# A change to a kernel

A Trainium2 kernel in raw Bass. Each change is traced through the code before it is run; then its result is given, and at the end why.

## The inputs

From the reference program:

~~~python
D_MODEL = 2048
BATCH = 1
SEQ = 512
DEPTH = 2
PLE_DIM = 256
HEAD_DIM = 128
NSA_HEADS = D_MODEL // 256
NSA_KV_GROUPS = 2
NSA_HPG = NSA_HEADS // NSA_KV_GROUPS
NSA_WIDTH = NSA_HEADS * HEAD_DIM
KV_W = NSA_KV_GROUPS * HEAD_DIM
CMP_LEN = 32
CMP_STRIDE = 16
SEL_BLOCK = 64
SEL_TOPK = 16
WINDOW = 512
Q_BLOCK = 128
HG_HEADS = D_MODEL // 256
HG_DK = 128
HG_DV = 128
HG_WIDTH = HG_HEADS * HG_DV
HG_CHUNK = 64
CONV_CH = D_MODEL
CONV_K = 31
N_EVEN = (DEPTH + 1) // 2
N_ODD = DEPTH // 2
DEEPNORM_ALPHA = (2.0 * DEPTH) ** 0.25
DEEPNORM_BETA = (8.0 * DEPTH) ** -0.25
LN_EPS = 1e-5
EVEN_SPLITS = (NSA_WIDTH, KV_W, KV_W, KV_W, KV_W, KV_W, KV_W, NSA_HEADS * 3, NSA_WIDTH,
               HG_HEADS * HG_DK, HG_HEADS * HG_DK, HG_WIDTH, HG_WIDTH)
EVEN_IN = sum(EVEN_SPLITS)
kernel_name = "hybrid_nsa_hgrn2_conformer_deepnorm"
_drawn_inputs = setup_inputs
def setup_inputs(seed: int = 0) -> dict:
    key = jax.random.key(seed)
    ks = jax.random.split(key, 24)
    def nrm(k, shape, scale):
        return jax.random.normal(k, shape, jnp.float32) * scale
    cw = CMP_LEN * HEAD_DIM
    return {
        'x': nrm(ks[0], (BATCH, SEQ, D_MODEL), 1.0),
        'p': nrm(ks[1], (DEPTH, BATCH, SEQ, PLE_DIM), 1.0),
        'ev_w_in': nrm(ks[2], (N_EVEN, D_MODEL, EVEN_IN), D_MODEL ** -0.5),
        'ev_cmp_pe_k': nrm(ks[3], (N_EVEN, CMP_LEN, HEAD_DIM), 0.1),
        'ev_cmp_w1_k': nrm(ks[4], (N_EVEN, cw, HEAD_DIM), cw ** -0.5),
        'ev_cmp_w2_k': nrm(ks[5], (N_EVEN, HEAD_DIM, HEAD_DIM), HEAD_DIM ** -0.5),
        'ev_cmp_pe_v': nrm(ks[6], (N_EVEN, CMP_LEN, HEAD_DIM), 0.1),
        'ev_cmp_w1_v': nrm(ks[7], (N_EVEN, cw, HEAD_DIM), cw ** -0.5),
        'ev_cmp_w2_v': nrm(ks[8], (N_EVEN, HEAD_DIM, HEAD_DIM), HEAD_DIM ** -0.5),
        'ev_hg_norm': 1.0 + nrm(ks[9], (N_EVEN, HG_WIDTH), 0.1),
        'hgrn_lb': nrm(ks[10], (N_EVEN, HG_HEADS * HG_DK), 1.0),
        'ev_w_out': nrm(ks[11], (N_EVEN, NSA_WIDTH + HG_WIDTH, D_MODEL),
                        (NSA_WIDTH + HG_WIDTH) ** -0.5 * DEEPNORM_BETA),
        'od_w_in': nrm(ks[12], (N_ODD, D_MODEL, 3 * CONV_CH), D_MODEL ** -0.5),
        'od_conv_w': nrm(ks[13], (N_ODD, CONV_K, CONV_CH), CONV_K ** -0.5),
        'od_conv_b': nrm(ks[14], (N_ODD, CONV_CH), 0.02),
        'od_ln_g': 1.0 + nrm(ks[15], (N_ODD, CONV_CH), 0.1),
        'od_ln_b': nrm(ks[16], (N_ODD, CONV_CH), 0.02),
        'od_w_out': nrm(ks[17], (N_ODD, CONV_CH, D_MODEL), CONV_CH ** -0.5 * DEEPNORM_BETA),
        'post_ln_g': 1.0 + nrm(ks[18], (DEPTH, D_MODEL), 0.1),
        'post_ln_b': nrm(ks[19], (DEPTH, D_MODEL), 0.02),
        'ple_w': nrm(ks[20], (DEPTH, PLE_DIM, D_MODEL), PLE_DIM ** -0.5),
        'ple_gate_w': nrm(ks[21], (DEPTH, D_MODEL, D_MODEL), D_MODEL ** -0.5),
    }
def setup_inputs(seed=0):
    import zlib
    import numpy as np
    out = dict(_drawn_inputs(seed))
    spreads = {}
    factors = {'ev_cmp_pe_k': 8.0,
     'ev_cmp_w1_k': 8.0,
     'ev_cmp_w2_k': 8.0,
     'ev_cmp_pe_v': 8.0,
     'ev_hg_norm': 4.736,
     'od_conv_b': 8.0,
     'od_ln_g': 3.973,
     'od_ln_b': 24.696}
    for name, (base, spread) in spreads.items():
        noise = np.random.default_rng([zlib.crc32(name.encode()), seed]).standard_normal(out[name].shape)
        drawn = base * np.exp(spread * noise) if base else spread * noise
        out[name] = __import__('jax').numpy.asarray(drawn.astype(out[name].dtype))
    for name, factor in factors.items():
        out[name] = (out[name] * factor).astype(out[name].dtype)
    return out
~~~

## The kernel

This version passes the check below. Parts that the changes do not touch are left out, as marked.

~~~python
import numpy as np
from contextlib import ExitStack
import concourse.bass as bass
from concourse import mybir
P = 128
T = 512
D = 2048
KC = D // P
NT = T // P
HEADS = 8
GROUPS = 2
HPG = HEADS // GROUPS
# ... lines 13 to 24 left out
GATE_ROWS = GATE_LOW + 3 * HEADS
W_KV = 0
W_HEAD = 13
W_PLE = ((61, 78), (143, 160))
W_OUT = (62, 144)
# ... lines 30 to 39 stand in the diff
COPIES = 8
HALF = P // 2
MASKS = P + len(HALVES) * HALF
C_LNG = 0
C_LNB = C_LNG + 32
# ... lines 45 to 58 left out
def constants():
# ... lines 60 to 70 left out
    masks[:, :P] = np.eye(P)
    s, u = np.arange(P)[:, None], np.arange(P)
    for e, half in enumerate(HALVES):
        second = u[u % (2 * half) >= half]
        masks[:, P + e * HALF:P + (e + 1) * HALF] = (s // (2 * half) == second // (2 * half)) & (s % (2 * half) < half)
# ... lines 76 to 82 stand in the diff
    def n(self, off=0):
        return self.var * self.mul + (self.base + off) if self.mul else self.base + off
    def half(self, off=0):
        return self.var * (self.mul // 2) + (self.base // 2 + off) if self.mul else self.base // 2 + off
    def plus(self, k):
        return Idx(self.base + k, self.mul, self.var)
    @property
    def slot(self):
        return self.base % 2
# ... lines 92 to 94 left out
def build(nc, xT, wall, w1, w2, pT, par_in, masks_in, out):
    F = mybir.dt.float32
    R = mybir.dt.float32r
# ... lines 98 to 101 left out
    x2_dram = nc.dram_tensor("x2_residual", [P, KC * T], F).ap()
    with ExitStack() as ctx:
        def sb(name, shape, dt=F):
            return ctx.enter_context(nc.sbuf_tensor(name, shape, dt))
        sems = {}
        def S(name):
            if name not in sems:
                sems[name] = ctx.enter_context(nc.semaphore(name))
            return sems[name]
        w_raw = sb("w_raw", [P, 2, D])
        w_hi = sb("w_hi", [P, 2, D], R)
        w_lo = sb("w_lo", [P, 2, D], R)
        a_hi = sb("a_hi", [P, KC, T], R)
        a_lo = sb("a_lo", [P, KC, T], R)
        Y = sb("Y", [P, KC * T])
        Z = sb("Z", [P, KC * T])
        tmp = sb("tmp", [P, 2688])
        par = sb("par", [P, NPAR])
        msk = sb("msk", [P, MASKS], U8)
        ones = sb("ones", [P, P])
        p_hi = sb("p_hi", [P, PLE_K, T], R)
        p_lo = sb("p_lo", [P, PLE_K, T], R)
        bias = sb("bias", [P, T + NT * NCMP])
        kcs = sb("kcs", [P, GROUPS, NCMP + T])
        ring_last = sb("ring_last", [P, T])
        ones_r = sb("ones_r", [P, P], R)
        sq_hi = sb("sq_hi", [P, T], R)
        sq_lo = sb("sq_lo", [P, T], R)
        vc4 = sb("vc4", [P, GROUPS, P])
        gates = sb("gates", [P, 3 * HEADS, NT])
        mx = sb("mx", [P, 12])
        nmx = sb("nmx", [P, 12])
        rsum = sb("rsum", [P, 12])
        rg = sb("rg", [P, 12])
        eglast = sb("eglast", [P, NT])
        stat = sb("stat", [P, 5 * NT])
        lb = sb("lb", [P, 4, HEADS])
        ident = par[:, C_ID:C_ID + P]
        def pcol(c, j):
            return par[:, ds(j + c, 1)] if not isinstance(j, int) else par[:, c + j:c + j + 1]
        def chunk(buf, j):
            return buf[:, ds(j * T, T)] if not isinstance(j, int) else buf[:, j * T:(j + 1) * T]
        kwT, vs, vw = [[Z[:, (2 * n + g) * T:(2 * n + g + 1) * T] for g in range(GROUPS)] for n in range(1, 4)]
        kcT = [kcs[:, g, 0:NCMP] for g in range(GROUPS)]
        ksT = [kcs[:, g, NCMP:NCMP + T] for g in range(GROUPS)]
        qp = Z[:, 0:NT * (P + HALF)].rearrange("p (c n) -> p c n", c=NT)
        qq, pair = qp[:, :, 0:P], qp[:, :, P:P + HALF]
        ZU = 8 * T
        prob = Z[:, ZU:ZU + 1280]
        qT = Z[:, ZU + 1280:ZU + 1792]
        ring = [Z[:, ZU + T * r:ZU + T * (r + 1)] for r in range(3)] + [ring_last[:, :]]
        kp = Z[:, ZU:ZU + T]
        probT = Z[:, ZU + 1792:ZU + 3072]
        viT = Z[:, ZU + 1792:ZU + 1792 + T]
        kpT = Z[:, ZU + 1792 + T:ZU + 1792 + 2 * T]
        gg = Z[:, ZU + 3072:ZU + 3584]
        vi = gg
        kk = Z[:, ZU + 3584:ZU + 4096]
        blk = [Z[:, ZU + n * CMP_LEN * HALF:ZU + (n + 1) * CMP_LEN * HALF].rearrange("p (l n) -> p l n", l=CMP_LEN) for n in range(2)]
# ... lines 161 to 179 left out
        ln_shift = diag_d = tmp[:, 2 * T:3 * T]
        ln_sqs = tmp[:, 3 * T:4 * T]
        UW = T + CONV_K - 1
        ln_sum = diag_r = tmp[:, 2 * UW + 2 * T:2 * UW + 3 * T]
# ... lines 184 to 186 left out
        c_sq = [Z[:, 12 * T:13 * T], Z[:, 13 * T:14 * T]]
        c_sqs = Z[:, 14 * T:15 * T]
        p_raw1 = Z[:, 14 * T:16 * T]
        POFF = (0, 128, 384, 768)
        TOFF = (0, 512, 1024, 896)
        def prob_of(ti):
            return prob[:, POFF[ti]:POFF[ti] + (ti + 1) * P]
        def pb(name):
            return ctx.enter_context(nc.psum_tensor(name, [P, T], F))
        G = [pb("G0"), pb("G1")]
# ... lines 197 to 202 stand in the diff
        SCORES = ((3, X[0], 0), (2, X[1], NCMP), (0, X[2], 288 + NCMP), (1, X[2], NCMP))
        CMP_SCORES = ((X[2], 288), (X[2], 0), (X[1], 0), (X[2], 448))
        def drained(g):
            return S(f"bank_free{g.slot}"), g.half(1)
        def frees(ins, g):
            ins.then_inc(S(f"bank_free{g.slot}"), 1)
        def landed(w):
            return S(f"w_landed{w.slot}"), w.half(1) * 16
        def after(name, n, steps):
            return S(name), steps + LN_COUNTS[name] * n
# ... lines 213 to 218 left out
        def before(w):
            return Idx(w.base - 6, w.mul, w.var)
        block = ctx.enter_context(nc.Block())
        @block.sync
        def _(sp):
            for q in range(4):
                at = slice(q * 4 * T, (q + 1) * 4 * T)
                sp.dma_start(w_raw[:, 0, quarter(q)], wall[0][:, quarter(q)]).then_inc(S(quarter_landed(0, q)), 16)
                sp.dma_start(Z[:, at], xT[:, at]).then_inc(S(f"x_landed{q}"), 16)
                sp.dma_start(w_raw[:, 1, quarter(q)], wall[1][:, quarter(q)]).then_inc(S(quarter_landed(1, q)), 16)
            sp.wait_ge(S("w_split"), 1)
            sp.dma_start(w_raw[:, 0, :], wall[2]).then_inc(S("w_landed0"), 16)
            with sp.Fori(0, (W_TILES - 3) // 2) as i:
                for k in range(2):
                    sp.wait_ge(S("w_split"), i * 2 + (k + 2))
                    sp.dma_start(w_raw[:, 1 - k, :], wall[ds(i * 2 + (k + 3), 1)].rearrange("a p n -> p (a n)")).then_inc(
                        S(f"w_landed{1 - k}"), 16)
        @block.gpsimd
        def _(pool):
# ... lines 238 to 243 left out
            pool.wait_ge(S("p_split"), 1)
            pool.dma_start(p_raw0[:, 0:MASKS], masks_in).then_inc(S("msk_landed"), 16)
            def residual(layer):
                for n in range(4):
                    pool.wait_ge(S(f"act_split{layer}"), 4 * (n + 1))
# ... lines 249 to 254 stand in the diff
                        S(f"x1_split{layer}"), 1)
            def store(layer):
                dst = (x2_dram, out)[layer]
                with pool.Fori(0, KC) as j:
                    pool.wait_ge(S(f"x_out{layer}"), j + 1)
                    pool.dma_start(chunk(dst, j), chunk(Y, j)).then_inc(S(f"stored{layer}"), 16)
# ... lines 261 to 265 left out
            def split(k, i=0):
                w = Idx(W_CONV + k, 0 if isinstance(i, int) else 10, i)
                pool.wait_ge(S("w_hi"), w.n(1))
                pool.wait_ge(S("w_split"), w.n())
                pool.tensor_tensor(w_lo[:, w.slot, :], w_raw[:, w.slot, :], w_hi[:, w.slot, :].bitcast(F),
                                   ALU.subtract).then_inc(S("w_split"), 1)
            def passed():
                pool.sem_inc(S("pool_passed"), 1)
            def sum_c(j):
# ... lines 275 to 277 left out
                pool.tensor_tensor(ln_sum, ln_sum, chunk(Y, j), ALU.add).then_inc(S("first_summed"), 1)
            def centre_c(c):
                pool.wait_ge(S("conv_done"), c + 2)
                passed()
                pool.tensor_tensor(chunk(Y, c), chunk(Y, c), c_shift, ALU.subtract).then_inc(S("centred"), 1)
# ... lines 283 to 285 left out
                pool.tensor_tensor(ln_sum, ln_sum, chunk(Y, c), ALU.add).then_inc(S("c_summed"), 1)
# ... lines 287 to 315 left out
        def _(pe):
            def mm(o, l, r, start=True, stop=True):
                return pe.matmul(o, l, r, start=start, stop=stop)
            def gemm(w, g):
                pe.wait_ge(S("w_split"), w.n(1))
                wait(pe, S(f"bank_free{g.slot}"), g.half())
                o = G[g.slot][:, :]
                for k in range(KC):
                    hi, lo = w_hi[:, w.slot, k * P:(k + 1) * P], w_lo[:, w.slot, k * P:(k + 1) * P]
# ... lines 325 to 328 left out
            def gate_gemm(w, g):
                pe.wait_ge(S("w_split"), w.n(1))
                pe.wait_ge(S(f"bank_free{g.slot}"), g.half())
                for half in range(2):
                    ts = slice(half * T // 2, (half + 1) * T // 2)
                    for k in range(KC):
                        both = w_hi[:, w.slot, k * P:(k + 1) * P]
                        mm(G[g.slot][:, ts], both, a_hi[:, k, ts], k == 0, False)
                        last = mm(G[g.slot][:, ts], both, a_lo[:, k, ts], False, k == KC - 1)
                last.then_inc(S("gemm_done"), 1)
            def gemm_pair(w, g, acts, between=None, quarters=False):
                for k in range(KC + LAG):
                    for n, kn in ((0, k), (1, k - LAG)):
# ... lines 342 to 344 left out
                        if quarters and kn % 4 == 0:
                            pe.wait_ge(*((S("quarter_split"), kn // 2 + n + 1) if kn < 12 else (S("w_split"), n + 1)))
                        elif kn == 0:
                            pe.wait_ge(S("w_split"), wn.n(1))
                            pe.wait_ge(S(f"bank_free{gn.slot}"), gn.half())
                        if n == 0:
                            pe.wait_ge(S(acts), k + 1)
                        o, at = G[gn.slot][:, :], slice(kn * P, (kn + 1) * P)
                        hi, lo = w_hi[:, wn.slot, at], w_lo[:, wn.slot, at]
# ... lines 354 to 358 left out
                    if between and k in between:
                        between[k]()
            def gemms(w, g, n):
                with pe.Fori(0, n // 2) as i:
                    for k in range(2):
                        gemm(Idx(w + k, 2, i), Idx(g + k, 2, i))
            def ple_pack(layer, u, cs=range(8)):
                w = Idx(W_PLE[layer][u])
                for c in cs:
# ... lines 368 to 376 stand in the diff
                        mm(o, hi, p_hi[:, k, :], k == 0, False)
                        mm(o, hi, p_lo[:, k, :], False, False)
                        last = mm(o, lo, p_hi[:, k, :], False, k == PLE_K - 1)
                    last.then_inc(S("gemm_done" if c == 7 else "ple_done"), 1)
            pe.wait_ge(S("ones_set"), 1)
            for _ in range(WARM_UP):
                mm(X[0][:, 0:P], ones[:, :], ones[:, :])
            gemm_pair(0, 0, "x_split", quarters=True)
            gemms(2, 2, 4)
            for n in range(2):
# ... lines 387 to 389 left out
                for l in range(CMP_LEN):
                    rows = slice(l % 2 * HALF, (l % 2 + 1) * HALF)
                    last = mm(X[n][rows, 0:P], blk[n][:, l, :], w1_sb[n][:, l * P:(l + 1) * P],
# ... lines 393 to 396 left out
            for n in range(2):
                mm(TB[n][:, 0:HALF], hidden[n], ident[:, 0:HALF], True, False)
                last = mm(TB[n][:, 0:HALF], hidden[n], ident[:, HALF:P], False, True)
# ... lines 400 to 403 left out
            mm(X[2][:, 0:GROUPS * NCMP], w2_sb[:, 0:P], gel_k)
            for g in range(GROUPS):
                last = mm(TB[2][:, g * P:(g + 1) * P], gel_v[:, g * P:(g + 1) * P], w2_sb[:, P:2 * P])
            last.then_inc(S("cmp_done"), 1)
            gemm(Idx(8), Idx(8))
            for n in range(4):
# ... lines 410 to 415 left out
                for m in range(NT):
                    at = slice(m * P, (m + 1) * P)
                    last = pe.transpose(TB[n % 2][:, at], vT2[:, (n % 2) * T + m * P:(n % 2) * T + (m + 1) * P], ident)
# ... lines 419 to 431 left out
            def turn_probs(cmp_too, sem):
                if cmp_too:
                    pe.transpose(TB[2][:, 256:384], probc, ident)
# ... lines 435 to 445 left out
            def level(h, l):
                pe.wait_ge(S("level_ready"), h * LEVELS + l + 1)
                for c in range(NT):
# ... lines 449 to 455 left out
                    half = HALVES[e]
# ... lines 457 to 477 left out
            def square_sums(h):
                pe.wait_ge(S("sq_split"), h)
                mm(X[1][:, :], ones_r[:, :], sq_hi[:, :], True, False)
                mm(X[1][:, :], ones_r[:, :], sq_lo[:, :], False, True).then_inc(S("ms_done"), 1)
# ... lines 482 to 559 left out
            def shift(sem, n):
                pe.wait_ge(sem, n)
                mm(X[0][:, :], ones[:, :], ln_sum).then_inc(S("shift_done"), 1)
            def token_mean(n):
                pe.wait_ge(*after("shift_ready", n, 1))
                pe.wait_ge(*after("c_summed", n, KC))
                to_tokens(X[0], ln_sum).then_inc(S("mean_sum"), 1)
            def token_var(n, sqs):
                pe.wait_ge(*after("sq_summed", n, KC))
                to_tokens(TB[2], sqs).then_inc(S("var_sum"), 1)
            def spread_mean(n, diag):
                pe.wait_ge(*after("diag_d", n, 1))
                mm(X[1][:, :], ones[:, :], diag).then_inc(S("mean_spread"), 1)
            def spread_dev(n):
                pe.wait_ge(*after("diag_r", n, 1))
                mm(X[2][:, :], ones[:, :], diag_r).then_inc(S("dev_spread"), 1)
# ... lines 576 to 610 left out
        def _(act):
            f = act.activation
            def split(w):
                act.wait_ge(*landed(w))
                if w.mul or w.base >= 2:
                    act.wait_ge(S("gemm_done"), w.n(-1))
                f(w_hi[:, w.slot, :], w_raw[:, w.slot, :], ACT.Copy).then_inc(S("w_hi"), 1)
            def high(j, sem):
                f(a_hi[:, j, :], chunk(Y, j), ACT.Copy).then_inc(S(sem), 1)
            def split_quarter(n, q):
                act.wait_ge(S(quarter_landed(n, q)), 16)
                f(w_hi[:, n, quarter(q)], w_raw[:, n, quarter(q)], ACT.Copy).then_inc(S("w_hi" if q == 3 else "quarter_hi"), 1)
            for q in range(4):
                split_quarter(0, q)
                act.wait_ge(S(f"x_landed{q}"), 16)
                for k in range(4 * q, 4 * q + 4):
                    f(a_hi[:, k, :], chunk(Z, k), ACT.Copy).then_inc(S("x_hi"), 1)
                split_quarter(1, q)
            for i in range(1, 13):
                split(Idx(i + 1))
                t = Idx(i - 1)
                if i == 2:
                    act.wait_ge(S("p0_landed"), 16)
                    f(p_hi[:, :, :].rearrange("p k t -> p (k t)"), p_raw0, ACT.Copy).then_inc(S("p_hi"), 1)
                if i == 3:
                    act.wait_ge(S("lb_step"), 1)
                    f(lb[:, 0, :], lb[:, 0, :], ACT.Exp).then_inc(S("lb_exp"), 1)
# ... lines 638 to 646 left out
                if i == 6:
                    act.wait_ge(S("cmp_hidden"), 2)
                    for n in range(2):
                        f(hidden[n], X[n][:, 0:P], ACT.Copy).then_inc(S("hidden_copied"), 1)
                if i == 7:
                    act.wait_ge(S("hidden_summed"), 1)
                    f(gel_k, TB[0][:, 0:GROUPS * NCMP], ACT.Gelu_apprx_tanh).then_inc(S("gelu_done"), 1)
# ... lines 654 to 658 left out
            def prev_hz(h, hz):
                act.wait_ge(S("gemm_done"), hz.n(1))
                f(sg, G[hz.slot][:, :], ACT.Sigmoid).then_inc(S("sg_hz"), 1)
                act.wait_ge(S("vi_turned"), h)
                act.wait_ge(S("decay_q"), h)
                f(vi, TB[0][:, :], ACT.Copy).then_inc(S("vi_ready"), 1)
            def prev_square(h):
                act.wait_ge(S("o_done"), h)
                f(sq_h, TB[0][:, :], ACT.Square).then_inc(S("sq_ready"), 1)
                f(osb, TB[0][:, :], ACT.Copy).then_inc(S("o_copied"), 1)
                act.wait_ge(S("sq_ready"), h)
                f(sq_hi[:, :], sq_h, ACT.Copy).then_inc(S("sq_hi"), 1)
            def prev_rms(h):
                act.wait_ge(S("ms_ready"), h)
                f(rst_h, rst_h, ACT.Ln).then_inc(S("rms_log"), 1)
                act.wait_ge(S("rms_log"), h)
                f(rst_h, rst_h, ACT.Exp, scale=-0.5).then_inc(S("rms_inv"), 1)
            def head(h, first=False):
# ... lines 677 to 681 left out
                def decay(e):
                    act.wait_ge(S("gap"), h * 13 + 2 * e + 3)
                    buf = ring[e % 4] if e >= 0 else pair
                    f(buf, buf, ACT.Exp).then_inc(S("decay"), 1)
# ... lines 686 to 695 left out
                frees(f(qT, G[w[0].slot][:, :], ACT.Copy, scale=P ** -0.5), w[0])
                if first:
                    act.wait_ge(S("gates_turned"), 1)
                    f(gates[:, :, :], TB[2][:, 256:256 + 24 * NT].rearrange("p (t b) -> p b t", t=NT), ACT.Sigmoid).then_inc(
# ... lines 700 to 706 left out
                f(sg, G[w[1].slot][:, :], ACT.Sigmoid).then_inc(S("sg_nz"), 1)
# ... lines 708 to 711 left out
                for ti in range(NT):
                    f(probc31[:, ti, :], probc31[:, ti, :], ACT.Exp, bias=nmx[:, 4 + ti:5 + ti],
# ... lines 714 to 717 left out
                f(kk, G[w[2].slot][:, :], ACT.Sigmoid, scale=-1.0).then_inc(S("sg_not"), 1)
                frees(f(sg, G[w[2].slot][:, :], ACT.Sigmoid), w[2])
                act.wait_ge(S("turned_s"), h + 1)
                f(probT[:, 0:T], TB[0][:, :], ACT.Copy).then_inc(S("probT_a"), 1)
# ... lines 722 to 724 left out
                f(gg, sg, ACT.Ln).then_inc(S("logf"), 1)
                split(w[5])
                act.wait_ge(S("turned_w"), h + 1)
                f(probT[:, 0:T], TB[0][:, :], ACT.Copy).then_inc(S("probT_a"), 1)
                act.wait_ge(S("gemm_done"), w[3].n(1))
                act.wait_ge(S("logf"), h + 1)
                f(sg, G[w[3].slot][:, :], ACT.Sigmoid).then_inc(S("sg_hq"), 1)
# ... lines 732 to 738 left out
                frees(f(viT, G[w[4].slot][:, :], ACT.Copy), w[4])
                if not first:
                    act.wait_ge(S("y_hgrn"), h)
                f(qg, gg, ACT.Exp).then_inc(S("decay_q"), 1)
                act.wait_ge(S("gap_k"), h + 1)
                f(kpT[:, 0:3 * P], kpT[:, 0:3 * P], ACT.Exp).then_inc(S("decay_k"), 1)
# ... lines 745 to 747 left out
            with act.Fori(1, HEADS) as h:
                head(h)
            def ple_out(layer, u, c):
                g = Idx(G_PLE[layer][u] + c)
                if c == 7:
# ... lines 753 to 759 stand in the diff
                ple_out(0, 0, c)
                high(c, "act_hi0")
            split(Idx(W_OUT[0] + 1))
            prev_square(HEADS)
            for c in range(8, KC - 1):
                high(c, "act_hi0")
            def square(n, c, dst, used):
                act.wait_ge(*after("centred", n, c + 1))
# ... lines 768 to 779 stand in the diff
                    prev_rms(HEADS)
                    act.wait_ge(S("y_hgrn"), HEADS)
                    high(KC - 1, "act_hi0")
                n_ln = 2 * layer
                with act.Fori(0, KC // 4) as i:
                    for k in range(2):
                        split(Idx(w + 2 + k, 2, i))
                split(Idx(w + 10))
                for c in range(3):
                    square(n_ln, c, ln_sq[c % 2], 1 if c == 2 else None)
                with act.Fori(0, 3) as i:
                    for k in range(2):
                        split(Idx(w + 11 + k, 2, i))
                        for n in range(2):
                            c = 3 + 2 * k + n
                            square(n_ln, i * 4 + c, ln_sq[c % 2], i * 4 + (c - 1))
                split(Idx(w + 17))
# ... lines 797 to 803 stand in the diff
                for c in range(2, 5):
                    ple_out(layer, 1, c)
                for j in range(KC):
                    act.wait_ge(*after("normed", n_ln, j + 1))
                    f(chunk(Y, j), chunk(Y, j), ACT.Identity, scale=pcol(C_LNG + KC * layer, j),
                      bias=pcol(C_LNB + KC * layer, j)).then_inc(S("x1_ready"), 1)
                    if j >= 4:
# ... lines 811 to 820 stand in the diff
                    frees(f(ln_sq[g.slot], G[g.slot][:, :], ACT.Sigmoid), g)
                w, g = W_GATE[layer], G_GATE[layer]
                for j in range(2):
                    split(Idx(w + j + 2))
                    gate(Idx(w + j), Idx(g + j), 0)
# ... lines 826 to 829 left out
                gate_end = W_GATE[layer] + KC
# ... lines 831 to 846 left out
            f(p_hi[:, :, :].rearrange("p k t -> p (k t)"), p_raw1, ACT.Copy).then_inc(S("p_hi"), 1)
            def c_tile(k, i=0):
                mul = 0 if isinstance(i, int) else 10
                return Idx(W_CONV + k, mul, i), Idx(G_CONV + k, mul, i)
            def silu_z(k, j, i=0):
                w, g = c_tile(k, i)
                act.wait_ge(S("gemm_done"), w.n(1))
                frees(f(chunk(Z, j), G[g.slot][:, :], ACT.Silu), g)
            def gate_b(k, a, i):
# ... lines 856 to 858 left out
                frees(f(conv_sg, G[g.slot][:, :], ACT.Sigmoid), g)
# ... lines 860 to 869 left out
                conv_slots(i, False)
            act.wait_ge(*after("shift_done", 1, 1))
            f(c_shift, X[0][:, :], ACT.Copy, scale=1.0 / (C_FIRST * P)).then_inc(S("shift_ready"), 1)
            act.wait_ge(S("p_split"), 2)
            with act.Fori(2, 4) as i:
                conv_slots(i, True)
            split(Idx(W_CONV + 42))
# ... lines 877 to 883 stand in the diff
                split(Idx(W_CONV + 44 + q))
                if q == 2:
                    act.wait_ge(*after("var_sum", 1, 1))
                silu_z(42 + q, 10 + q)
                for j in range(4 * q, 4 * q + 4):
                    act.wait_ge(*after("normed", 1, j + 1))
                    f(chunk(Y, j), chunk(Y, j), ACT.Silu, scale=pcol(C_CG, j), bias=pcol(C_CB, j)).then_inc(S("silu_c"), 1)
# ... lines 891 to 894 left out
            for c in range(KC):
                if c < 8:
                    act.wait_ge(S("gated"), c + 1)
                    ple_out(1, 0, c)
# ... lines 899 to 904 left out
        def _(dve):
            tt, ts, stt = dve.tensor_tensor, dve.tensor_scalar, dve.scalar_tensor_tensor
            def split(w):
                dve.wait_ge(S("w_hi"), w.n(1))
                tt(w_lo[:, w.slot, :], w_raw[:, w.slot, :], w_hi[:, w.slot, :].bitcast(F), ALU.subtract).then_inc(S("w_split"), 1)
            def low(j, src, hi_sem, sem, n=None):
                dve.wait_ge(S(hi_sem), j + 1)
                tt(a_lo[:, j, :], src, a_hi[:, j, :].bitcast(F), ALU.subtract).then_inc(S(sem), 1)
            def p_low(raw, n):
                dve.wait_ge(S("p_hi"), n)
                tt(p_lo[:, :, :].rearrange("p k t -> p (k t)"), raw,
                   p_hi[:, :, :].rearrange("p k t -> p (k t)").bitcast(F), ALU.subtract).then_inc(S("p_split"), 1)
# ... lines 917 to 921 left out
            def value_tile(n):
                dve.wait_ge(S("v_turned"), n + 1)
                dve.tensor_copy((vs + vw)[n], TB[n % 2][:, :]).then_inc(S("v_ready"), 1)
            dve.memset(ones[:, :], 1.0).then_inc(S("ones_set"), 1)
            dve.wait_ge(S("ones_set"), 1)
            dve.tensor_copy(ones_r[:, :], ones[:, :]).then_inc(S("ones_set"), 1)
            dve.memset(gel_v, 0.0).then_inc(S("pads_set"), 1)
            dve.memset(probc, 0.0).then_inc(S("pads_set"), 1)
            def split_quarter(n, q):
                dve.wait_ge(*((S("w_hi"), n + 1) if q == 3 else (S("quarter_hi"), 2 * q + n + 1)))
                tt(w_lo[:, n, quarter(q)], w_raw[:, n, quarter(q)], w_hi[:, n, quarter(q)].bitcast(F), ALU.subtract).then_inc(
                    S("w_split" if q == 3 else "quarter_split"), 1)
            for q in range(4):
                split_quarter(0, q)
                for k in range(4 * q, 4 * q + 4):
                    low(k, chunk(Z, k), "x_hi", "x_split")
                split_quarter(1, q)
            def split_gates(w):
                dve.wait_ge(S("w_hi"), w.n(1))
                lows = [b[:, w.slot, :].rearrange("p (k c) -> p k c", k=KC)[:, :, GATE_LOW:GATE_ROWS] for b in (w_hi, w_raw)]
                tt(lows[0], lows[1], lows[0].bitcast(F), ALU.subtract).then_inc(S("w_split"), 1)
            for i in range(1, 13):
# ... lines 944 to 948 left out
                if i == 2:
                    p_low(p_raw0, 1)
                    raw = par[:, C_LBRAW:C_LBRAW + HEADS]
                    tt(lb[:, 0, :], raw, raw, ALU.subtract).then_inc(S("lb_step"), 1)
# ... lines 953 to 966 left out
                if i == 5:
# ... lines 968 to 970 left out
                    dve.reciprocal(lb[:, 1, :], lb[:, 0, :]).then_inc(S("lb_step"), 1)
# ... lines 972 to 974 left out
                    tt(lb[:, 2, :], lb[:, 1, :], lb[:, 1, :], ALU.subtract).then_inc(S("lb_step"), 1)
                    dve.wait_ge(S("lb_step"), 4)
                    ts(lb[:, 3, :], lb[:, 2, :], -1.0, 1.0, ALU.mult, ALU.add).then_inc(S("lb_step"), 1)
                if i == 8:
                    dve.wait_ge(S("cmp_done"), 1)
                    dve.tensor_copy(kcs[:, :, 0:NCMP], X[2][:, 0:GROUPS * NCMP].rearrange("p (g n) -> p g n", g=GROUPS)).then_inc(
                        S("cmp_ready"), 1)
                    dve.tensor_copy(vc4[:, :, :].rearrange("p g d -> p (g d)"), TB[2][:, 0:GROUPS * P]).then_inc(S("cmp_ready"), 1)
                if 10 <= i:
                    value_tile(i - 10)
            def prev_hz(h, hz):
                dve.wait_ge(S("kp_turned"), h)
                dve.tensor_copy(kp[:, 0:3 * P], TB[1][:, 0:3 * P]).then_inc(S("kp_ready"), 1)
                dve.wait_ge(S("sg_hz"), h)
                frees(tt(hz_s, G[hz.slot][:, :], sg, ALU.mult), hz)
            def prev_state(h):
                dve.wait_ge(S("sums_done"), h)
                dve.tensor_copy(state[:, 0:P], TB[2][:, 0:P]).then_inc(S("state_step"), 1)
                dve.wait_ge(S("state_step"), h * 2 - 1)
                stt(state[:, P:2 * P], state[:, 0:P], eglast[:, 1:2], TB[2][:, P:2 * P], op0=ALU.mult, op1=ALU.add).then_inc(
# ... lines 995 to 998 left out
            def split_square(h):
                dve.wait_ge(S("sq_hi"), h)
                tt(sq_lo[:, :], sq_h, sq_hi[:, :].bitcast(F), ALU.subtract).then_inc(S("sq_split"), 1)
            def prev_ms(h):
                dve.wait_ge(S("ms_done"), h)
                ts(rst_h, X[1][:, :], 1.0 / P, EPS, ALU.mult, ALU.add).then_inc(S("ms_ready"), 1)
            def prev_y(h):
# ... lines 1006 to 1008 left out
                stt(chunk(Y, h + (HEADS - 1)), osb, pcol(C_NORM - 1, h), hz_s, op0=ALU.mult, op1=ALU.mult).then_inc(S("y_hgrn"), 1)
            def head(h, first=False):
# ... lines 1011 to 1018 left out
                def normalise(branch_cols, n_exps, n_norms):
                    lo, hi = branch_cols[0][0], branch_cols[-1][0] + 4
                    dve.wait_ge(S("exps"), h * 12 + n_exps)
                    dve.reciprocal(rg[:, lo:hi], rsum[:, lo:hi]).then_inc(S("norms"), 1)
# ... lines 1023 to 1033 left out
                def gap_pair():
                    g = tiled(gg, 2)
                    tt(pair, g[:, :, :, 1], g[:, :, :, 0], ALU.subtract).then_inc(S("gap"), 1)
# ... lines 1037 to 1039 left out
                def gap(e):
# ... lines 1041 to 1043 left out
                    tt(r1, ref, g1, ALU.subtract).then_inc(S("gap"), 1)
                    tt(r2, g2, ref, ALU.subtract).then_inc(S("gap"), 1)
# ... lines 1046 to 1063 left out
                def take_level(l):
# ... lines 1065 to 1067 left out
                    half = HALVES[l - 1]
# ... lines 1069 to 1079 left out
                if first:
                    dve.wait_ge(S("gates_step"), 1)
                    gc = gates[:, :, :].rearrange("p (h b) t -> p h b t", b=3)[:, :, 0, 0]
                    ts(gc, gc, pcol(C_SEEN, 0), None, ALU.mult).then_inc(S("gates_step"), 1)
# ... lines 1084 to 1087 left out
                ts(bias[:, 0:T], par[:, C_DIST:C_DIST + T], slope, None, ALU.mult).then_inc(S("bias_ready"), 1)
                ts(bias[:, T:], par[:, C_DISTC:C_DISTC + NT * NCMP], slope, None, ALU.mult).then_inc(S("bias_ready"), 1)
# ... lines 1090 to 1099 left out
                ts(nmx[:, 0:8], mx[:, 0:8], -1.0, None, ALU.mult).then_inc(S("neg_max"), 1)
                normalise(((0, 1), (4, 0)), 8, 1)
                for ti in range(NT):
                    ts(prob_of(ti), prob_of(ti), rg[:, ti:ti + 1], None, ALU.mult).then_inc(S("probs"), 1)
# ... lines 1104 to 1108 left out
                ts(nmx[:, 8:12], mx[:, 8:12], -1.0, None, ALU.mult).then_inc(S("neg_max"), 1)
# ... lines 1110 to 1112 left out
                ts(sg, sg, omlb, lbh, ALU.mult, ALU.add).then_inc(S("f_step"), 1)
                dve.wait_ge(S("f_step"), h + 1)
                ts(sg, sg, LN_FLOOR, None, ALU.max).then_inc(S("f_ready"), 1)
                ts(kk, kk, omlb, None, ALU.mult).then_inc(S("k_ready"), 1)
                dve.tensor_copy(probT[:, T:2 * T], TB[1][:, :]).then_inc(S("probT_v"), 1)
                dve.tensor_copy(probT[:, 2 * T:2 * T + 256], TB[2][:, 0:256]).then_inc(S("probT_v"), 1)
# ... lines 1119 to 1123 left out
                for ti in range(NT):
                    ts(prob_of(ti), prob_of(ti), rg[:, 8 + ti:9 + ti], None, ALU.mult).then_inc(S("probs"), 1)
                dve.wait_ge(S("logf"), h + 1)
                for c in range(NT):
                    at = gg[:, c * P:(c + 1) * P]
                    dve.tensor_tensor_scan(at, ones[:, :], at, 0.0, ALU.mult, ALU.add).then_inc(S("scan"), 1)
                split(w[5])
                dve.wait_ge(S("turned_w"), h + 1)
                dve.tensor_copy(probT[:, T:2 * T], TB[1][:, :]).then_inc(S("probT_v"), 1)
                dve.tensor_copy(probT[:, 2 * T:2 * T + 256], TB[2][:, 0:256]).then_inc(S("probT_v"), 1)
# ... lines 1134 to 1140 left out
                frees(tt(qq, *[b.rearrange("p (c n) -> p c n", c=NT) for b in (G[w[3].slot][:, :], sg)], ALU.mult), w[3])
# ... lines 1142 to 1150 left out
                tt(chunk(Y, h), O[:, :], nz_s, ALU.mult).then_inc(S("y_attn"), 1)
                g3 = gg[:, 0:3 * P].rearrange("p (c t) -> p c t", c=NT - 1)
                tt(kpT[:, 0:3 * P].rearrange("p (c t) -> p c t", c=NT - 1), g3[:, :, P - 1:P].broadcast_to([P, NT - 1, P]), g3,
                   ALU.subtract).then_inc(S("gap_k"), 1)
# ... lines 1155 to 1177 left out
            for c in range(4):
                low(c, chunk(Y, c), "act_hi0", "act_split0")
            prev_state(HEADS)
            for c in range(4, 8):
                low(c, chunk(Y, c), "act_hi0", "act_split0")
            split(Idx(W_OUT[0] + 1))
            split_square(HEADS)
            for c in range(8, KC - 1):
                low(c, chunk(Y, c), "act_hi0", "act_split0")
            def centre(n, c):
                tt(chunk(Y, c), chunk(Y, c), c_shift if n == 1 else ln_shift, ALU.subtract).then_inc(S("centred"), 1)
            def add_last(n, c, sqs, sq):
                dve.wait_ge(*after("centred", n, c + 1))
                dve.wait_ge(*after("c_summed", n, c))
                tt(ln_sum, ln_sum, chunk(Y, c), ALU.add).then_inc(S("c_summed"), 1)
# ... lines 1193 to 1199 stand in the diff
                              src.unsqueeze(2).broadcast_to([P, NT, P]), ALU.mult)
                step = S("ln_step")
                dve.wait_ge(*after("mean_sum", n, 1))
                ts(mean, X[0][:, 0:NT], 1.0 / D, None, ALU.mult).then_inc(step, 1)
                dve.wait_ge(*after("ln_step", n, 1))
                stt(off, mean, -1.0, mean, op0=ALU.mult, op1=ALU.mult).then_inc(step, 1)
                dve.wait_ge(*after("ln_step", n, 2))
                ts(off, off, EPS, None, ALU.add).then_inc(step, 1)
                dve.wait_ge(*after("ln_step", n, 3))
# ... lines 1209 to 1217 stand in the diff
                dve.wait_ge(*after("var", n, 1))
                tt(rr, rr, var, ALU.mult).then_inc(step, 1)
                dve.wait_ge(*after("ln_step", n, 5))
                stt(dev, rr, 1.5, dev, op0=ALU.add, op1=ALU.mult).then_inc(step, 1)
                dve.wait_ge(*after("ln_step", n, 6))
                spread(diag_r, dev).then_inc(S("diag_r"), 1)
            def minus_mean(j):
                tt(chunk(Y, j), chunk(Y, j), X[1][:, :], ALU.subtract).then_inc(S("less_mean"), 1)
            def over_deviation(n, j):
                dve.wait_ge(*after("less_mean", n, j + 1))
                tt(chunk(Y, j), chunk(Y, j), X[2][:, :], ALU.mult).then_inc(S("normed"), 1)
            def second_part(layer):
                w, g = W_OUT[layer], G_OUT[layer]
                n_ln = 2 * layer
                def out_chunk(w, g, j):
                    dve.wait_ge(S("gemm_done"), w.n(1))
                    frees(stt(chunk(Y, j), chunk(Y, j), ALPHA, G[g.slot][:, :], op0=ALU.mult, op1=ALU.add), g)
                if layer == 0:
                    prev_ms(HEADS)
                    prev_y(HEADS)
                    low(KC - 1, chunk(Y, KC - 1), "act_hi0", "act_split0")
                dve.memset(ln_sum, 0.0).then_inc(S("sums_set"), 1)
                dve.wait_ge(*after("sums_set", n_ln, 1))
                for n in range(4):
                    dve.wait_ge(S(f"res_landed{layer}_{n}"), 16)
                with dve.Fori(0, KC // 4) as i:
                    for k in range(2):
# ... lines 1245 to 1247 left out
                        if k:
                            dve.wait_ge(*after("half_summed", n_ln, i * 2 + 1))
                        tt(ln_sum, ln_sum, chunk(Y, i * 2 + k), ALU.add).then_inc(S("half_summed"), 1)
                def centre_all(cs, slot, others):
                    for c in cs:
                        tt(chunk(Y, c), chunk(Y, c), ln_shift, ALU.subtract).then_inc(S("centred"), 1)
                    for n, c in enumerate(cs):
                        dve.wait_ge(*after("centred", n_ln, c + 1))
                        if others or n:
                            dve.wait_ge(*after("c_summed", n_ln, c))
                        tt(ln_sum, ln_sum, chunk(Y, c), ALU.add).then_inc(S("c_summed"), 1)
                    for n, c in enumerate(cs):
                        dve.wait_ge(*after("squared", n_ln, c + 1))
                        if others or n:
                            dve.wait_ge(*after("sq_summed", n_ln, c))
# ... lines 1263 to 1265 left out
                dve.wait_ge(*after("shift_done", n_ln, 1))
                ts(ln_shift, X[0][:, :], 2.0 / D, None, ALU.mult).then_inc(S("shift_ready"), 1)
                dve.memset(ln_sum, 0.0).then_inc(S("sums_set"), 1)
                dve.memset(ln_sqs, 0.0).then_inc(S("sums_set"), 1)
                dve.wait_ge(*after("shift_ready", n_ln, 1))
                dve.wait_ge(*after("sums_set", n_ln, 3))
# ... lines 1272 to 1274 left out
                        split(Idx(w + 11 + k, 2, i))
                        out_chunk(Idx(w + 9 + k, 2, i), Idx(g + 9 + k, 2, i), i * 2 + (9 + k))
                        dve.wait_ge(*drained(Idx(g + 9 + k, 2, i)))
                        centre_all([i * 4 + (3 + 2 * k), i * 4 + (4 + 2 * k)], 1, True)
                out_chunk(Idx(w + 15), Idx(g + 15), KC - 1)
# ... lines 1280 to 1286 stand in the diff
                dve.wait_ge(*after("dev_spread", n_ln, 1))
                for j in range(KC):
                    over_deviation(n_ln, j)
                    if j + 3 < KC:
                        minus_mean(j + 3)
                    if j == 9:
                        split(Idx(w + 18))
                def gate(g, j, n_gate):
                    dve.wait_ge(*drained(g))
                    tt(ln_sq[g.slot], ln_sq[g.slot], chunk(Z, j), ALU.mult).then_inc(S("ple_gated"), 1)
                    dve.wait_ge(S("ple_gated"), n_gate)
                    tt(chunk(Y, j), chunk(Y, j), ln_sq[g.slot], ALU.add).then_inc(S(f"x_out{layer}"), 1)
                w, g = W_GATE[layer], G_GATE[layer]
                with dve.Fori(0, KC // 2 - 1) as i:
                    for k in range(2):
# ... lines 1302 to 1306 left out
                if layer == 0:
                    for j in range(3):
                        low(j, chunk(Y, j), "x2_hi", "x2_split")
                gate(Idx(g + KC - 1), KC - 1, layer * KC + KC)
            second_part(0)
            for j in range(3, KC):
                low(j, chunk(Y, j), "x2_hi", "x2_split")
# ... lines 1314 to 1323 left out
            EVEN, ODD = TB[0][:, :], TB[1][:, :]
            def conv(j, k, i, u):
                w, g = Idx(W_CONV + k, 10, i), Idx(G_CONV + k, 10, i)
                dve.wait_ge(S("gemm_done"), w.n(1))
                dve.wait_ge(*drained(Idx(g.base - 1, 10, i)))
                frees(tt(U[u][:, CONV_K - 1:UW], G[g.slot][:, :], conv_sg, ALU.mult), g)
                dve.wait_ge(*drained(g))
                for n in range(CONV_K):
                    src, acc = U[u][:, n:n + T], (EVEN, ODD)[n % 2]
                    cw = par[:, ds(j * CONV_K + (C_CW + n), 1)]
                    if n == 0:
                        dve.wait_ge(S("conv_done"), j + 1)
                        ts(acc, src, cw, pcol(C_CBIAS, j), ALU.mult, ALU.add).then_inc(S("tap"), 1)
                    elif n == 1:
                        ts(acc, src, cw, None, ALU.mult).then_inc(S("tap"), 1)
# ... lines 1339 to 1342 left out
                dve.tensor_copy(chunk(Y, j), ODD).then_inc(S("odd_copied"), 1)
                dve.wait_ge(S("odd_copied"), j + 1)
                tt(chunk(Y, j), chunk(Y, j), EVEN, ALU.add).then_inc(S("conv_done"), 1)
# ... lines 1346 to 1357 left out
            def gate_c(j):
                dve.wait_ge(S("silu_c"), j + 1)
                if j >= 12:
                    dve.wait_ge(*drained(Idx(G_CONV + 32 + j)))
                tt(chunk(Y, j), chunk(Y, j), chunk(Z, j), ALU.mult).then_inc(S("gated"), 1)
            dve.wait_ge(*after("mean_spread", 1, 1))
            minus_mean(0)
            dve.wait_ge(*after("dev_spread", 1, 1))
# ... lines 1366 to 1373 left out
            dve.wait_ge(S("w_split"), W_OUT[1])
# ... lines 1375 to 1438 left out
~~~

## The check

Each version is built for the chip and then run in the instruction-level simulator with its race detector on. The run must end, and the outputs must be finite and agree with the reference within bounds. A version can fail by a data race, a semaphore race, a deadlock, NaN or inf, wrong values, a read of memory that it has not written, or a refusal by the build. The simulator fills memory that was never written with NaN and refuses most reads of bytes that still belong to an earlier tile.

## Change 1, to the kernel above

~~~diff
--- before.py
+++ after.py
@@ -30,10 +30,11 @@
 W_GATE = (79, 161)
 W_CONV = 95
 W_TILES = 177
-G_PLE = ((61, 85), (157, 181))
-G_OUT = (69, 165)
-G_GATE = (93, 189)
-G_CONV = 109
+G_PLE = ((61, 85), (154, 178))
+G_OUT = (69, 162)
+G_GATE = (90, 183)
+G_CONV = 106
+LATE = 5
 LEVEL_ROWS = (64, 96, 128, 128, 128, 128)
 HALVES = (64, 32, 16, 8, 4, 2, 1)
 LEVELS = 7
@@ -76,7 +77,7 @@
     return cols, masks
 LN_COUNTS = dict(
     half_summed=4, shift_done=1, shift_ready=1, sums_set=3, centred=16, c_summed=16, squared=16, sq_summed=16, mean_sum=1,
-    var_sum=1, ln_step=6, var=1, ln_log=1, ln_guess=1, diag_d=1, diag_r=1, mean_spread=1, dev_spread=1, less_mean=16, normed=16)
+    var_sum=1, ln_step=6, var=1, ln_guess=1, diag_d=1, diag_r=1, mean_spread=1, dev_spread=1, less_mean=16, normed=16)
 class Idx:
     def __init__(self, base, mul=0, var=0):
         self.base, self.mul, self.var = base, mul, var
@@ -197,6 +198,7 @@
         X = [pb("X0"), pb("X1"), pb("X2")]
         TB = [pb("T0"), pb("T1"), pb("T2")]
         O = X[0]
+        LATE_BANKS = (TB[0], TB[1], X[0])
         NEAR_BANKS = (X[1], TB[2])
         LEVEL_AT = (None, (X[2], 0), (X[2], 256), (X[0], 0), (X[0], 256), (X[1], 0), (X[1], 256))
         LEVEL_BANK_DONE = (1, 3, 3, 5, 5, 7, 7)
@@ -249,6 +251,11 @@
                     src = (xT, x2_dram)[layer][:, n * 4 * T:(n + 1) * 4 * T]
                     pool.dma_start(Y[:, n * 4 * T:(n + 1) * 4 * T], src).then_inc(S(f"res_landed{layer}_{n}"), 16)
             def x1_low(layer):
+                w = Idx(W_GATE[layer])
+                pool.wait_ge(S("w_hi"), w.n(1))
+                pool.wait_ge(S("w_split"), w.n())
+                pool.tensor_tensor(w_lo[:, w.slot, :], w_raw[:, w.slot, :], w_hi[:, w.slot, :].bitcast(F),
+                                   ALU.subtract).then_inc(S("w_split"), 1)
                 for j in range(KC):
                     pool.wait_ge(S(f"x1_hi{layer}"), j + 1)
                     pool.tensor_tensor(a_lo[:, j, :], chunk(Y, j), a_hi[:, j, :].bitcast(F), ALU.subtract).then_inc(
@@ -368,9 +375,12 @@
                     if c == 0:
                         pe.wait_ge(S("w_split"), w.n(1))
                         pe.wait_ge(S("p_split"), layer + 1)
-                    g = Idx(G_PLE[layer][u] + c)
-                    pe.wait_ge(S(f"bank_free{g.slot}"), g.half())
-                    o = G[g.slot][:, :]
+                    if u == 1 and c >= LATE:
+                        o = LATE_BANKS[c - LATE][:, :]
+                    else:
+                        g = Idx(G_PLE[layer][u] + c)
+                        pe.wait_ge(S(f"bank_free{g.slot}"), g.half())
+                        o = G[g.slot][:, :]
                     for k in range(PLE_K):
                         at = (c * PLE_K + k) * P
                         hi, lo = w_hi[:, w.slot, at:at + P], w_lo[:, w.slot, at:at + P]
@@ -753,7 +763,10 @@
                     act.wait_ge(S("gemm_done"), W_PLE[layer][u] + 1)
                 else:
                     act.wait_ge(S("ple_done"), 14 * layer + 7 * u + c + 1)
-                frees(f(chunk(Z, 8 * u + c), G[g.slot][:, :], ACT.Copy), g)
+                if u == 1 and c >= LATE:
+                    f(chunk(Z, 8 * u + c), LATE_BANKS[c - LATE][:, :], ACT.Copy)
+                else:
+                    frees(f(chunk(Z, 8 * u + c), G[g.slot][:, :], ACT.Copy), g)
             prev_hz(HEADS, Idx(W_PLE[0][0] - 1))
             split(Idx(W_OUT[0]))
             for c in range(8):
@@ -768,12 +781,6 @@
                 if used is not None:
                     act.wait_ge(*after("sq_summed", n, used))
                 f(dst, chunk(Y, c), ACT.Square).then_inc(S("squared"), 1)
-            def deviation(n):
-                var, dev = stat[:, 2 * NT:3 * NT], stat[:, 3 * NT:4 * NT]
-                act.wait_ge(*after("var", n, 1))
-                f(dev, var, ACT.Ln).then_inc(S("ln_log"), 1)
-                act.wait_ge(*after("ln_log", n, 1))
-                f(dev, dev, ACT.Exp, scale=-0.5).then_inc(S("ln_guess"), 1)
             def second_part(layer):
                 w, g = W_OUT[layer], G_OUT[layer]
                 if layer == 0:
@@ -797,7 +804,6 @@
                 square(n_ln, KC - 1, ln_sq[1], KC - 2)
                 ple_out(layer, 1, 0)
                 ple_out(layer, 1, 1)
-                deviation(n_ln)
                 def x1_high(j):
                     act.wait_ge(S("x1_ready"), layer * KC + j + 1)
                     high(j, f"x1_hi{layer}")
@@ -811,10 +817,11 @@
                         x1_high(j - 1)
                     elif j < 3:
                         x1_high(j)
-                        ple_out(layer, 1, j + 5)
                     if j == 6:
                         split(Idx(w + 18))
                 x1_high(KC - 1)
+                for c in range(LATE, 8):
+                    ple_out(layer, 1, c)
                 def gate(w, g, n_out):
                     act.wait_ge(S("gemm_done"), w.n(1))
                     wait(act, S(f"x_out{layer}"), n_out)
@@ -877,7 +884,6 @@
             silu_z(40, 8)
             square(1, KC - 2, c_sq[0], KC - 2)
             square(1, KC - 1, c_sq[1], None)
-            deviation(1)
             split(Idx(W_CONV + 43))
             silu_z(41, 9)
             for q in range(4):
@@ -1193,7 +1199,7 @@
                 dve.wait_ge(*after("squared", n, c + 1))
                 dve.wait_ge(*after("sq_summed", n, c))
                 tt(sqs, sqs, sq, ALU.add).then_inc(S("sq_summed"), 1)
-            def statistics(n, diag_of_mean, between=None):
+            def statistics(n, diag_of_mean):
                 mean, off, var, dev, rr = [stat[:, k * NT:(k + 1) * NT] for k in range(5)]
                 def spread(dst, src):
                     return tt(dst.rearrange("p (c t) -> p c t", c=NT), ident.unsqueeze(1).broadcast_to([P, NT, P]),
@@ -1209,9 +1215,9 @@
                 dve.wait_ge(*after("var_sum", n, 1))
                 stt(var, TB[2][:, 0:NT], 1.0 / D, off, op0=ALU.mult, op1=ALU.add).then_inc(S("var"), 1)
                 dve.wait_ge(*after("centred", n, KC))
+                dve.wait_ge(*after("var", n, 1))
+                ts(dev, var, -0.5, None, ALU.mult).then_inc(S("ln_guess"), 1)
                 spread(diag_of_mean, mean).then_inc(S("diag_d"), 1)
-                if between:
-                    between()
                 dve.wait_ge(*after("ln_guess", n, 1))
                 stt(rr, dev, -0.5, dev, op0=ALU.mult, op1=ALU.mult).then_inc(step, 1)
                 dve.wait_ge(*after("ln_step", n, 4))
@@ -1280,7 +1286,7 @@
                 dve.wait_ge(*drained(Idx(g + 15)))
                 centre(n_ln, KC - 1)
                 add_last(n_ln, KC - 1, ln_sqs, ln_sq[1])
-                statistics(n_ln, diag_d, lambda: split(Idx(w + 17)))
+                statistics(n_ln, diag_d)
                 dve.wait_ge(*after("mean_spread", n_ln, 1))
                 for j in range(3):
                     minus_mean(j)
~~~

### Trace

1. The hunks in order.
 - Constants: `G_PLE`, `G_OUT`, `G_GATE`, `G_CONV` are renumbered, and `LATE = 5` is new.
 - `LN_COUNTS` loses `ln_log`.
 - `LATE_BANKS` is `(TB[0], TB[1], X[0])`.
 - Pool `x1_low` first splits tile `W_GATE[layer]` into `w_lo` and increments `w_split`.
 - PE `ple_pack` sends c = 5, 6, 7 of u = 1 to the late banks with no `bank_free` wait.
 - ACT `ple_out` reads those banks without an increment.
 - ACT `deviation` (Ln, then Exp with scale -0.5) is removed, with both calls.
 - ACT's late `ple_out` calls move after `x1_high(KC - 1)`.
 - DVE `statistics` loses `between` and gains a wait on `var` and a `ts` producing `dev` and `ln_guess`.
 - The call with `split(Idx(w + 17))` becomes `statistics(n_ln, diag_d)`.

2. Bank numbering.
 - Layer 0: u = 0 uses 61..68, OUT 69..84, and u = 1 now 85..89. GATE is 90..105 and CONV starts at 106.
 - The old 109 to 157 span is 48 banks; the new 106 to 154 is also 48.
 - Layer 1: 154..161, OUT 162..177, PLE 178..182, GATE 183.
 - The sequence is dense. Bank 90 has slot 0 and needs 45 frees, which is the count of even indices 0..88. Bank 183 has slot 1 and needs 91, the count of odd indices 1..181.
 - The parity of GATE and CONV flips, but the printed users take `g.slot` and `g.half`, so the counts agree.

3. Do the late chunks keep their counters? PE still increments `ple_done` for c = 5 and 6, and `gemm_done` for c = 7. ACT waits `14 * layer + 7 * u + c + 1`, for instance 13 for c = 5 in layer 0, and `gemm_done` 79 for c = 7. The counts are unchanged. PE's late chunks no longer wait for ACT frees, so moving the ACT reads to the end of the loop cannot block `split(Idx(w + 18))`, which needs `gemm_done` 79.

4. Are the late banks free? TB[0] was last read by ACT `prev_square`. `y_hgrn` and the later output work stand between that read and PLE u = 1. In layer 1, TB[0] and TB[1] are the convolution accumulators, finished before the output GEMMs. X[0] holds the token sum that DVE reads in `ts(mean, X[0][:, 0:NT], ...)`. Whether PE issues c = 7 after `spread_mean`, whose `diag_d` wait follows that DVE read, lies in left-out lines. In the old code c = 7 needed c = 5 freed, which happened in ACT after `normed`, hence after `dev_spread`. PE's unchanged issue order therefore had to place c = 7 after `spread_dev`, or the passing code would block. With that order the read of X[0] is complete before c = 7 writes.

5. Late Z chunks: ACT writes `chunk(Z, 13..15)` with no increment. DVE `gate` reads them after `drained(g)` of the matching gate bank, which a later ACT instruction frees. The Trainium skill's PSUM page says that the ScalarE queue is strict FIFO and that engine-attached updates fire on completion. That later free therefore also follows the copies. The same frees precede any later convolution write to TB[0] or TB[1].

6. Pool split of tile 79 in layer 0: it waits `w_hi` 80 and `w_split` 79, then raises `w_split` to 80. Slot 1 matches. Its operands are in SBUF, which GPSIMD may read and write. ACT issues `split(Idx(w + 17))` before the last square, and DVE no longer splits that tile, so the total remains one increment per tile.

7. Can DVE's split of tile 80 pass it? DVE issues it at j == 9 after `w_hi` 81. ACT's split of 80 waits `gemm_done` 79, and the load of tile 80 waits `w_split` 79. No printed edge runs from pool's increment to DVE's. If pool were delayed enough, DVE's increment could meet a wait for 80. On the expected schedule pool starts near the last square. DVE reaches j == 9 only after the statistics chain, two PE spreads and some twenty full chunk operations. The hazard is open but needs a late pool.

8. New `ts`: `dev` and `var` are SBUF slices of `stat`, four columns each. The `var` wait covers the preceding write. `ln_guess` still rises once per norm, so its wait is satisfied for n = 0, 1 and 2. The removed Ln and Exp left no waiter on `ln_log` in the printed lines. The operands and ordering are sound.

9. What value does it hold? The removed code gave `dev = exp(-0.5 * ln(var))`, the reciprocal square root. The new line is `ts(dev, var, -0.5, None, ALU.mult)`, so `dev = -0.5 * var`. Could the refinement after it repair this?
 - `rr = (dev * -0.5) * dev`
 - `rr = rr * var`
 - `dev = (rr + 1.5) * dev`
 This is one Newton step for var^-0.5 and needs a close guess.

10. By hand with var = 1: dev = -0.5, rr = -0.125, and the result is (1.375)(-0.5) = -0.6875 where 1 is needed. With var = 2: dev = -1, rr = -0.5, rr times var = -1, and the result is 0.5 times -1 = -0.5 where 0.7071 is needed. With var = 0.25: dev = -0.125, rr = -0.0078125 and then -0.001953, and the result is about -0.187 where 2 is needed. In all three the sign and size are both wrong, and the values are finite for ordinary variances.

11. Where it goes: `spread(diag_r, dev)` puts it on the diagonal, PE spreads it into X[2], and `over_deviation` multiplies every Y chunk by it. ACT then applies scale and bias. Every normalised activation is wrong in layer 0, in the convolution norm (n = 1) and in the last norm (n = 2), which directly makes the output. No later line cancels the factor. For growth to inf, var would have to become enormous. A result of order var^4 from variances of a few units, or of some hundreds at the convolution norm, stays within fp32 there; the last norm's variance is not worked out here.

12. Ranking: the `ALU.mult` guess gives wrong numbers on every schedule. The unordered pair of `w_split` increments in step 7 is a possible semaphore race and the main rival. The forecast is finite output that misses the reference.

Verdict before the run: it gives wrong values (chance of passing: 2 in 100).

### Result

The version failed with a semaphore race.

~~~text
SemaphoreRace: DVE (I-7199) increments semaphore 112:w_split from 80 to 81 and is not ordered after SP (I-9196)'s wait for it >= 80, which can be met by Pool (I-113) (incremented it to 80) and also by this update: on hardware the wait may pass after either.
~~~

## Trying a fix

Step 7 found this: Pool's increment of `w_split` to 80 (tile 79) and DVE's to 81 (tile 80) are unordered, so SP's wait for 80 accepts either. DVE must wait for 80 first. Steps 9 and 10's `ALU.mult` guess is mended too, with `ALU.pow`.

~~~diff
--- before.py
+++ after.py
@@ -1217,5 +1217,5 @@
                 dve.wait_ge(*after("centred", n, KC))
                 dve.wait_ge(*after("var", n, 1))
-                ts(dev, var, -0.5, None, ALU.mult).then_inc(S("ln_guess"), 1)
+                ts(dev, var, -0.5, None, ALU.pow).then_inc(S("ln_guess"), 1)
                 spread(diag_of_mean, mean).then_inc(S("diag_d"), 1)
                 dve.wait_ge(*after("ln_guess", n, 1))
@@ -1297,4 +1297,5 @@
                         minus_mean(j + 3)
                     if j == 9:
+                        dve.wait_ge(S("w_split"), w + 18)
                         split(Idx(w + 18))
                 def gate(g, j, n_gate):
~~~

DVE's increment to 81 now follows Pool's to 80 in layer 0, and likewise 163 follows 162 in layer 1. Pool needs only `w_hi` and DVE's earlier splits, so no printed cycle arises. The power gives the reciprocal square root that the Newton step expects. Remaining risks are whether `ALU.pow` is accepted, and the late banks, whose ordering rests partly on left-out PE lines. Chance of passing: 85 in 100.

The patched version was refused by the build.

~~~text
DOES NOT COMPILE: (TensorScalarPtr: I-7152)Source Kernel "kernel:"File "kernel.py",line 1219 [INTERNAL_ERROR] [NCC_IXCG864] ISA check failed
 6# 0x000055CE4EC4959B in bin/walrus_driver
[cut]
~~~

### A second try, on top of the first

The message (cut) no longer names `w_split`. The build refused line 1219, Step 9's guess as patched to `ALU.pow`, with an ISA check, so the first patch's second half fell short; whether the race is gone is not yet shown. Other `ts` calls with one immediate and `None` passed, so the power operation is the likely cause. `ALU.mult` cannot return, since -0.5 * var is no reciprocal square root. The repair must supply a close guess on DVE without ACT's Ln and Exp. Read as an int32, var's bits times -0.5 plus 1597463007 are such a guess: for var = 1, 1065353216 becomes 1064786399, or 0.966. The error is at most about 3.5 percent, too much for one Newton step, so three follow and `ln_step` counts 3 + 9 = 12.

~~~diff
--- before.py
+++ after.py
@@ -78,5 +78,5 @@
 LN_COUNTS = dict(
     half_summed=4, shift_done=1, shift_ready=1, sums_set=3, centred=16, c_summed=16, squared=16, sq_summed=16, mean_sum=1,
-    var_sum=1, ln_step=6, var=1, ln_guess=1, diag_d=1, diag_r=1, mean_spread=1, dev_spread=1, less_mean=16, normed=16)
+    var_sum=1, ln_step=12, var=1, ln_guess=1, diag_d=1, diag_r=1, mean_spread=1, dev_spread=1, less_mean=16, normed=16)
 class Idx:
     def __init__(self, base, mul=0, var=0):
@@ -1217,14 +1217,15 @@
                 dve.wait_ge(*after("centred", n, KC))
                 dve.wait_ge(*after("var", n, 1))
-                ts(dev, var, -0.5, None, ALU.pow).then_inc(S("ln_guess"), 1)
+                ts(dev.bitcast(mybir.dt.int32), var.bitcast(mybir.dt.int32), -0.5, 1597463007.0, ALU.mult, ALU.add).then_inc(
+                    S("ln_guess"), 1)
                 spread(diag_of_mean, mean).then_inc(S("diag_d"), 1)
                 dve.wait_ge(*after("ln_guess", n, 1))
-                stt(rr, dev, -0.5, dev, op0=ALU.mult, op1=ALU.mult).then_inc(step, 1)
-                dve.wait_ge(*after("ln_step", n, 4))
-                dve.wait_ge(*after("var", n, 1))
-                tt(rr, rr, var, ALU.mult).then_inc(step, 1)
-                dve.wait_ge(*after("ln_step", n, 5))
-                stt(dev, rr, 1.5, dev, op0=ALU.add, op1=ALU.mult).then_inc(step, 1)
-                dve.wait_ge(*after("ln_step", n, 6))
+                for r in range(3):
+                    stt(rr, dev, -0.5, dev, op0=ALU.mult, op1=ALU.mult).then_inc(step, 1)
+                    dve.wait_ge(*after("ln_step", n, 3 * r + 4))
+                    tt(rr, rr, var, ALU.mult).then_inc(step, 1)
+                    dve.wait_ge(*after("ln_step", n, 3 * r + 5))
+                    stt(dev, rr, 1.5, dev, op0=ALU.add, op1=ALU.mult).then_inc(step, 1)
+                    dve.wait_ge(*after("ln_step", n, 3 * r + 6))
                 spread(diag_r, dev).then_inc(S("diag_r"), 1)
             def minus_mean(j):
~~~

Multiply and add are ordinary Vector operations, and the Trainium skill's VectorE page says integer operands are converted to fp32, so only low bits of the guess are lost. Three steps take 3.5 percent to about 0.002, then 5e-6, then fp32 rounding. Every step waits for the one before, and the count of 12 matches. The int32 views with float immediates are the new risk, besides a fault that the first race hid. Chance of passing: 80 in 100.

The patched version passed the check.

The pass confirms that the patched version has no reported race and correct outputs; it was not run on a chip. The missing edge is cured, in layer 1 too, where the same line now waits for 162. DVE gives up splitting tile 80 or 162 while Pool is still on the tile before, and takes six more small steps per norm. No run tested the wait or the new guess alone, nor showed the `ALU.mult` values.

## Why change 1 failed

An increment that could also meet a wait must be ordered after that wait, or after the increments that the wait counted. The rule comes from the race message and the semantics of a wait for at least a count. In the original kernel DVE split both tiles, so its FIFO queue ordered the increments.

A chip is exposed too. If DVE incremented first, SP could overwrite `w_raw` under Pool. That order is unlikely and was not run.

The trace in hindsight. Step 7 reached the cause: "No printed edge runs from pool's increment to DVE's." It then closed it with "The hazard is open but needs a late pool", and step 12 ranked it below the arithmetic as merely possible. Both assumed that the checker needs the bad order to occur. The message shows the benign order, and still reports the missing edge.

Step 7 also did not name who waits for 80. SP's `sp.wait_ge(S("w_split"), i * 2 + (k + 2))` gives it at i = 39, k = 0, before tile 81 is loaded into slot 1 of `w_raw`, which Pool reads for tile 79. `pe.wait_ge(S("w_split"), wn.n(1))` for tile 79 is another such wait.

Step 2 has a slip that does not bear on the result. It says "The parity of GATE and CONV flips", but of these only `G_GATE[0]` (93 to 90) and `G_CONV` (109 to 106) flip; `G_GATE[1]` goes from 189 to 183 and stays odd. The parities of `G_PLE[1][0]`, `G_PLE[1][1]` and `G_OUT[1]` flip as well.

The second fault, `ts(dev, var, -0.5, None, ALU.mult)` as the guess, stands by the arithmetic of steps 9 and 10, though no run shows its values. In this kernel wrong values that stay finite stop nothing until outputs are compared. The patched version takes the guess from the bits of `var` and refines it in three Newton steps.

To carry over. When one increment of a counting semaphore moves to another engine, check that the old engine's next increment is ordered after the moved one, or after every wait for the moved one's count that it could meet in its place. A missing edge is reported even when the run takes the harmless order, so rank it above wrong values that only the final comparison would show.
